# A change to a kernel

A Trainium2 kernel in Tile. Each change is traced through the code before it is run; then its result is given, and at the end why.

## The inputs

From the reference program:

~~~python
D_MODEL = 1024
BATCH = 1
SEQ = 128
DEPTH = 2
DEC_BATCH = 1
DEC_SEQ = 256
PAST_LEN = 128
GRID_W = 64
D_MIX = 1024
EPS = 1e-6
ROPE_THETA = 10000.0
NEG_INF = -1e30
N_MOD = 9
D_FF = 2816
QBLOCK = 128
H_A = 4
KV_A = 2
G_A = H_A // KV_A
HD_A = 64
WINDOW_A = 128
BLOCK_A = 128
H_B = 4
DK_B = 64
DV_B = 64
CHUNK_B = 16
H_C = 4
Q_LORA_C = 256
KV_LORA_C = 128
NOPE_C = 64
ROPE_C = 32
V_C = 64
POOL_WINDOWS = (2, 4, 8, 16)
POOL_GROUPS = 4
POOL_CH = 64
SPLIT_SIZES = (H_A * HD_A, KV_A * HD_A, KV_A * HD_A,
               H_B * DK_B, H_B * DV_B, H_B * DK_B, H_B * DK_B, H_B * DV_B,
               Q_LORA_C, KV_LORA_C, ROPE_C,
               POOL_GROUPS * POOL_CH)
SPLIT_POINTS = tuple(int(s) for s in np.cumsum(SPLIT_SIZES)[:-1])
D_IN = int(sum(SPLIT_SIZES))
kernel_name = "hybrid_prefix_diffusion_trunk_step"
~~~

The reference program's inputs, by name, type and shape:

~~~text
x_prompt: float32 [1, 128, 1024]
x_sample: float32 [1, 256, 1024]
c: float32 [1, 1024]
c_ctx: float32 [1024]
cache_attn_k: float32 [1, 2, 2, 128, 64]
cache_attn_v: float32 [1, 2, 2, 128, 64]
state_hgrn: float32 [1, 2, 2, 4, 64, 64]
cache_mla_ckv: float32 [1, 2, 128, 128]
cache_mla_krope: float32 [1, 2, 128, 32]
w_ada: float32 [2, 1024, 9216]
b_ada: float32 [2, 9216]
norm_sub: float32 [2, 3, 1024]
w_ffn_gate: float32 [2, 2, 1024, 2816]
w_ffn_up: float32 [2, 2, 1024, 2816]
w_ffn_down: float32 [2, 2, 2816, 1024]
w_in: float32 [2, 1024, 2464]
w_out: float32 [2, 1024, 1024]
attn_sink: float32 [2, 4]
hgrn_lb_logits: float32 [2, 2, 256]
hgrn_out_norm: float32 [2, 64]
mla_q_norm: float32 [2, 256]
mla_kv_norm: float32 [2, 128]
mla_w_uq: float32 [2, 256, 384]
mla_w_ukv: float32 [2, 128, 512]
pool_w: float32 [2, 4, 64, 64]
pool_scale: float32 [2, 256]
final_norm: float32 [1024]
~~~

## The kernel

This version passes the check below. Parts that the changes do not touch are left out, as marked.

~~~python
import numpy as np
import concourse.bass as bass
import concourse.tile as tile
from concourse import mybir
from concourse._compat import with_exitstack
F32 = mybir.dt.float32
F32R = mybir.dt.float32r
U8 = mybir.dt.uint8
AF = mybir.ActivationFunctionType
ALU = mybir.AluOpType
AX = mybir.AxisListType
PSUM = bass.MemoryType.PSUM
P = 128
D = 1024
KD = D // P
TP, TS = 128, 256
T = TP + TS
NL = 2
NF = 22
HF = NF // 2
EPS = 1e-6
NEG = -1e30
SIDE = [
    [("DVE", 0, 4, 7, 12), ("DVE", 0, 3, 13, 18), ("DVE", 0, 5, 19, 24), ("DVE", 0, 7, 25, 30), ("DVE", 0, 6, 31, 37),
     ("PE", 0, 2, 0, 9)],
    [("DVE", 0, 8, 2, 10), ("DVE", 1, 1, 11, 16), ("DVE", 1, 0, 17, 23), ("DVE", 1, 2, 24, 30), ("DVE", 1, 4, 31, 37)],
    [("DVE", 1, 3, 8, 13), ("DVE", 1, 7, 14, 19), ("DVE", 1, 6, 20, 26), ("DVE", 1, 5, 27, 34)],
    [("DVE", 1, 8, 1, 9)]]
BLOCKS = ("ff", "fb", "bg", "bq", "ckv", "cq", "aq", "akv", "dh", "bi")
HALVES = [(n, c) for n in BLOCKS for c in range(2)]
OUT_PARTS = ((4, 5, 6, 7), (2, 3, 0, 1))
LOGEXP = "natural_log_exp_and_others"
O1, O2 = 8, 8 + TP + 8
PADT = O2 + TS + 8
@with_exitstack
def trunk(ctx, tc, a):
    nc = tc.nc
    V, S, G, PE = nc.vector, nc.scalar, nc.gpsimd, nc.tensor
    const = ctx.enter_context(tc.tile_pool(name="const", bufs=1))
    sb = ctx.enter_context(tc.tile_pool(name="sb", bufs=1))
    ps = ctx.enter_context(tc.tile_pool(name="ps", bufs=1, space=PSUM))
    cnt = [0]
    def nm(s):
        cnt[0] += 1
        return f"{s}_{cnt[0]}"
    def dbank(s):
        return ps.tile([P, 512], F32, tag="d", name=nm(s), bufs=2)
    def bank(s):
        return ps.tile([P, 512], F32, tag="b", name=nm(s), bufs=2)
    def hbank(s):
        return ps.tile([P, 2, 512], F32, tag="hb", name=nm(s), bufs=1)
    def xbank(s):
        return ps.tile([P, 2, 512], F32, tag="xb", name=nm(s), bufs=1)
    NSLOT = {"H": 14, "M": 8, "S": 8}
    WIDTH = {"H": 2 * T, "M": 2 * T, "S": 512}
    def slot(grp, s, *shapes, dt=F32):
        t, o, out = sb.tile([P, WIDTH[grp]], dt, tag=grp, name=nm(s), bufs=NSLOT[grp]), 0, []
        for sh in shapes:
            n = int(np.prod(sh))
            v = t[:, o:o + n]
            if len(sh) == 2:
                v = v.rearrange("p (a b) -> p a b", a=sh[0])
            elif len(sh) == 3:
                v = v.rearrange("p (a b c) -> p a b c", a=sh[0], b=sh[1])
            out.append(v)
            o += n
        assert o <= WIDTH[grp], (s, o)
        return out if len(out) > 1 else out[0]
    def one(s, dt=F32):
        return sb.tile([P, T], dt, tag="one", name=nm(s), bufs=4)
    def tiny(grp, s, n):
        return sb.tile([P, 8], F32, tag="tiny" + grp, name=nm(s), bufs=7)[:, :n]
    def cload(name, shape):
        t = const.tile(list(shape), F32, tag="c_" + name, name="c_" + name)
        nc.sync.dma_start(out=t, in_=a[name])
        return t
    NX = T + 2
    hh = const.tile([P, KD, NX], F32R, tag="hh", name="hh")
    hl = const.tile([P, KD, NX], F32R, tag="hl", name="hl")
    cT = cload("cT", [P, KD, 2])
    cpad = const.tile([P, KD, 32], F32, tag="cpad", name="cpad")
    V.memset(cpad, 0.0)
    S.activation(cpad[:, :, 0:2], cT, AF.Silu)
    ones = const.tile([P, P], F32, tag="ones", name="ones")
    V.memset(ones, 1.0)
    epsb = const.tile([P, 1], F32, tag="epsb", name="epsb")
    V.memset(epsb, EPS)
    mods = [const.tile([P, 72, 2], F32, tag=f"mod{l}", name=f"mod{l}") for l in range(NL)]
    def load_w(src, s):
        t = sb.tile([P, 1024], F32, tag="raw", name=nm("raw" + s), bufs=5)
        n = src.shape[-1]
        nc.sync.dma_start(out=t[:, :n], in_=src)
        return t[:, :n]
    def ada_end(l, n, acc):
        row = sb.tile([P, 256], F32, tag="adarow", name=nm("adarow"), bufs=1)
        V.tensor_copy(row, acc[:, :256])
        tr = bank("adat")
        for j in range(2):
            PE.transpose(tr[:, j * P:(j + 1) * P], row[:, j * P:(j + 1) * P], ident)
        V.tensor_tensor(
            mods[l][:, n * 8:(n + 1) * 8, :].rearrange("p (g j) t -> p j g t", g=4),
            tr[:, :256].rearrange("p (j g t) -> p j g t", j=2, g=4)[:, :, :, 0:2],
            bada[:, l, n * 8:(n + 1) * 8].rearrange("p (g j) -> p j g", g=4).unsqueeze(3).to_broadcast([P, 2, 4, 2]),
            op=ALU.add)
    def ada_load(l, n, k):
        return load_w(a["w_ada"][l, k * P:(k + 1) * P, n * D:(n + 1) * D], "ada")
    def ada_pe(l, n):
        acc = bank("ada")
        for k in range(KD):
            t = ada_load(l, n, k)
            for g in range(4):
                PE.matmul(acc[32 * g:32 * g + 32, :256], cpad[:, k, :], t[:, g * 256:(g + 1) * 256],
                          start=(k == 0), stop=(k == KD - 1))
            yield
        ada_end(l, n, acc)
        yield
    requests = {}
    def requests_of():
        for v in range(2):
            for z in range(2):
                t = slot("S", "req", (512,))
                nc.sync.dma_start(out=t, in_=a["c"][v:v + 1, z * 512:(z + 1) * 512].to_broadcast([P, 512]))
                S.activation(t, t, AF.Silu)
                requests[v, z] = t
        yield
    def ada_dve(l, n):
        sums = sb.tile([P, KD, 2, 2], F32, tag="adasum", name=nm("adasum"), bufs=2)
        for k in range(KD):
            t = load_w(a["w_adaT"][l, n, k], "ada")
            for v in range(2):
                for z in range(2):
                    V.scalar_tensor_tensor(xbank("junk")[:, 0, :], t[:, z * 512:(z + 1) * 512], 1.0, requests[v, z],
                                           op0=ALU.mult, op1=ALU.mult, accum_out=sums[:, k, v, z:z + 1])
            if k == KD - 1:
                m = mods[l][:, n * 8:(n + 1) * 8, :]
                V.tensor_tensor(m, sums[:, :, :, 0], sums[:, :, :, 1], op=ALU.add)
                V.tensor_tensor(m, m, bada[:, l, n * 8:(n + 1) * 8].unsqueeze(2).to_broadcast([P, KD, 2]), op=ALU.add)
            yield
    def coef(l, s):
        m = mods[l]
        at = const.tile([P, KD, 2], F32, tag=f"A{l}{s}", name=f"A{l}{s}")
        V.scalar_tensor_tensor(
            at, m[:, (3 * s + 1) * 8:(3 * s + 2) * 8, :], 1.0,
            norms[:, l, s, :].unsqueeze(2).to_broadcast([P, KD, 2]), op0=ALU.add, op1=ALU.mult)
        return at, m[:, 3 * s * 8:(3 * s + 1) * 8, :]
    def gate(l, s):
        gt = const.tile([P, KD, 2], F32, tag=f"G{l}{s}", name=f"G{l}{s}")
        V.tensor_scalar(gt, mods[l][:, (3 * s + 2) * 8:(3 * s + 3) * 8, :], 1.0 if s == 1 else 0.5, None, op0=ALU.mult)
        return gt
    def split_w(raw, s):
        n = raw.shape[-1]
        hi = sb.tile([P, 1024], F32R, tag="hi", name=nm("hi" + s), bufs=5)[:, :n]
        lo = sb.tile([P, 1024], F32R, tag="lo", name=nm("lo" + s), bufs=4)[:, :n]
        S.activation(hi, raw, AF.Copy)
        V.tensor_tensor(lo, raw, hi, op=ALU.subtract)
        return hi, lo
    def weights(src, s):
        return split_w(load_w(src, s), s)
    def mm3(out, w, o, x, first, last):
        wh, wl = w[0][:, o:o + P], w[1][:, o:o + P]
        PE.matmul(out, wh, x[0], start=first, stop=False)
        PE.matmul(out, wh, x[1], start=False, stop=False)
        PE.matmul(out, wl, x[0], start=False, stop=last)
    def split_act(src, hi, lo):
        S.activation(hi, src, AF.Copy)
        V.tensor_tensor(lo, src, hi, op=ALU.subtract)
    def rstd_of(dst, acc, n):
        S.activation(dst, acc, AF.Ln, bias=epsb, scale=1.0 / n)
        S.activation(dst, dst, AF.Exp, scale=-0.5)
        return dst
    class Sumsq:
        def __init__(self, apart=0):
            self.n, self.apart = 0, apart
        def add(self, k):
            if self.n == 0:
                self.acc = one("ssq")
                S.activation(self.acc, x[k], AF.Square)
            else:
                sq = one("sq")
                S.activation(sq, x[k], AF.Square)
                if self.n < KD - self.apart:
                    (V if self.n == KD - 1 else G).tensor_tensor(self.acc, self.acc, sq, op=ALU.add)
                self.last = sq
            self.n += 1
        def end(self):
            b = bank("ms")
            PE.matmul(b[:, :T], ones, self.acc, start=True, stop=not self.apart)
            if self.apart:
                PE.matmul(b[:, :T], ones, self.last, start=False, stop=True)
            return rstd_of(sb.tile([P, T], F32, tag="rstd", name=nm("rstd"), bufs=1), b[:, :T], D)
    def log_exp():
        tc.keep_in_program_order(S.preload_act_table_set(LOGEXP))
    def act_table(f):
        tc.keep_in_program_order(S.preload_act_table(f))
    GROUPS = ((0, slice(0, TP)), (1, slice(TP, T)))
    def shift(bt):
        S.activation(hh[:, :, T:], bt, AF.Copy)
        V.tensor_tensor(hl[:, :, T:], bt, hh[:, :, T:], op=ALU.subtract)
    def scaled(k, at):
        for g, cs in GROUPS:
            S.activation(hh[:, k, cs], x[k][:, cs], AF.Copy, scale=at[:, k, g:g + 1])
            V.scalar_tensor_tensor(hl[:, k, cs], x[k][:, cs], at[:, k, g:g + 1], hh[:, k, cs],
                                   op0=ALU.mult, op1=ALU.subtract)
    def normed(dst, b, rstd, f, ps=slice(0, P)):
        sh = tiny("s", "sh", 2)
        V.tensor_copy(sh[ps], b[ps, T:NX])
        V.tensor_tensor(dst[ps], b[ps, :T], rstd[ps], op=ALU.mult)
        for g, cs in GROUPS:
            S.activation(dst[ps, cs], dst[ps, cs], f, bias=sh[ps, g:g + 1])
    def add_x(k, b, gt):
        for g, cs in GROUPS:
            V.scalar_tensor_tensor(x[k][:, cs], b[:, cs], gt[:, k, g:g + 1], x[k][:, cs], op0=ALU.mult, op1=ALU.add)
    def ffn(l, i, rstd, ab, nxt, side, hook=None):
        side = side()
        gt = None
        ssq = Sumsq(int(l == NL - 1 and i == 1))
        h = [None] * KD
        def hidden(k):
            t, xr = slot("M", "h", (2, T), dt=F32R), one("xr")
            at, bt = ab
            for g, cs in GROUPS:
                V.scalar_tensor_tensor(xr[:, cs], x[k][:, cs], at[:, k, g:g + 1], rstd[:, cs],
                                       op0=ALU.mult, op1=ALU.mult)
                S.activation(t[:, 0, cs], xr[:, cs], AF.Identity, bias=bt[:, k, g:g + 1])
                V.scalar_tensor_tensor(t[:, 1, cs], xr[:, cs], bt[:, k, g:g + 1], t[:, 0, cs],
                                       op0=ALU.add, op1=ALU.subtract)
            h[k] = (t[:, 0, :], t[:, 1, :])
        for half in range(2):
            act = []
            for fi in range(HF):
                f = half * HF + fi
                w = [weights(a["w_gu"][l, i, f, :, z * D:(z + 1) * D], "gu") for z in range(2)]
                bg, bu = dbank("g"), dbank("u")
                early = f < 4
                order = [(z, k) for z in range(2) for k in range(KD)]
                if f == 0:
                    order.sort(key=lambda zk: zk[1])
                for z, k in order:
                    mm3((bg, bu)[z][:, :NX if early else T], w[z], k * P,
                        (hh[:, k, :], hl[:, k, :]) if early else h[k], k == 0, k == KD - 1)
                g, u = one("g"), one("u")
                if early:
                    sh = tiny("s", "sh", 2)
                    normed(g, bg, rstd, AF.Silu)
                    V.tensor_copy(sh, bu[:, T:NX])
                    V.tensor_tensor(u, bu[:, :T], rstd, op=ALU.mult)
                    for q, cs in GROUPS:
                        V.scalar_tensor_tensor(u[:, cs], u[:, cs], sh[:, q:q + 1], g[:, cs], op0=ALU.add, op1=ALU.mult)
                    for k in range(f * KD // 4, (f + 1) * KD // 4):
                        hidden(k)
                else:
                    S.activation(g, bg[:, :T], AF.Silu)
                    V.tensor_tensor(u, g, bu[:, :T], op=ALU.mult)
                if fi % 2 == 0:
                    ah = slot("H", "ah", (2, T), dt=F32R)
                    al = slot("H", "al", (2, T), dt=F32R)
                act.append((ah[:, fi % 2, :], al[:, fi % 2, :]))
                split_act(u, *act[-1])
                if f == NF - 1:
                    log_exp()
                if hook and f == 2:
                    hook()
                side()
            if gt is None:
                gt = gate(l, 2 * i)
            for j in range(KD):
                b = dbank("dn")
                fi = 0
                for z, n in ((0, 6), (1, 5)):
                    src = a["w_dn"][l, i, half, j]
                    w = weights(src[:, :6 * P] if z == 0 else src[:, 6 * P:], "dn")
                    for o in range(n):
                        mm3(b[:, :T], w, o * P, act[fi], fi == 0, fi == HF - 1)
                        fi += 1
                add_x(j, b, gt)
                if half == 1:
                    nxt(j)
                    ssq.add(j)
                side()
        return ssq
    done = {}
    def wait(*keys):
        while any(k not in done for k in keys):
            yield None
    def run(streams):
        live = [[t0, i, g] for i, (t0, g) in enumerate(streams)]
        while live:
            live.sort(key=lambda e: e[:2])
            e = live[0]
            try:
                d = next(e[2])
            except StopIteration:
                live.pop(0)
                continue
            if d is None:
                later = [o[0] for o in live if o is not e]
                assert later, "streams wait for each other"
                e[0] = max(e[0], min(later)) + 0.01
            else:
                e[0] += d
    def attend(tg, q_of, k_of, v_of, scale, dst, sink=None):
        for blk in range(3):
            kts = [0] if blk == 0 else [1, 2, 3]
            nk = len(kts) * P
            sc = xbank("sc")
            for u in range(2):
                PE.matmul(sc[:, u, :nk], q_of(u, blk), k_of(u, blk), start=True, stop=True)
            if sink is not None and blk > 0:
                cs = slice(P, 2 * P) if blk == 1 else slice(0, P)
                V.tensor_tensor(sc[:, :, cs], sc[:, :, cs],
                                amask[:, blk - 1, :].unsqueeze(1).to_broadcast([P, 2, P]), op=ALU.add)
            mx, ng, sm = (tiny(tg, s, 2) for s in ("mx", "ng", "sm"))
            V.tensor_reduce(mx, sc[:, :, :nk], axis=AX.X, op=ALU.max)
            if sink is not None:
                V.scalar_tensor_tensor(ng, mx, -scale, nsink[:, sink[0], sink[1]], op0=ALU.mult, op1=ALU.min)
            else:
                V.tensor_scalar(ng, mx, -scale, None, op0=ALU.mult)
            p = slot("M", "p", (2, 3 * P))
            for u in range(2):
                S.activation(p[:, u, :nk], sc[:, u, :nk], AF.Exp, scale=scale, bias=ng[:, u:u + 1],
                             accum_out=sm[:, u:u + 1])
            if sink is not None:
                es = tiny(tg, "es", 2)
                V.tensor_tensor(es, ng, sinkb[:, sink[0], sink[1]], op=ALU.add)
# ... lines 325 to 327 left out
            for u in range(2):
                S.activation(p[:, u, :nk], p[:, u, :nk], AF.Copy, scale=sm[:, u:u + 1])
            yield 4.0
            pt = slot("M", "pt", (2, 3 * P))
            for u in range(2):
                tr = bank("tr")
                for i in range(len(kts)):
                    PE.transpose(tr[:, i * P:(i + 1) * P], p[:, u, i * P:(i + 1) * P], ident)
                S.activation(pt[:, u, :nk], tr[:, :nk], AF.Copy)
            bo = bank("po")
            for i, kt in enumerate(kts):
                for u in range(2):
                    PE.matmul(bo[64 * u:64 * u + 64, :P], v_of(u, kt), pt[:, u, i * P:(i + 1) * P],
                              start=(i == 0), stop=(i == len(kts) - 1))
            S.activation(dst(blk), bo[:, :P], AF.Copy)
            yield 2.5
    def mixers(l, rstd, gt, nxt):
# ... lines 345 to 347 left out
        def put(name, v):
            done[name] = True
            res[name] = v
        HELD = [j for j in OUT_PARTS[0] if j in (0, 1, 6, 7)]
        def finish(j, src):
            if j in HELD:
                hi, lo = hh[:, j, :T], hl[:, j, :T]
            else:
                t = slot("M" if j in (4, 5) else "H", "mix", (2, T), dt=F32R)
                hi, lo = t[:, 0, :], t[:, 1, :]
            split_act(src, hi, lo)
            mix[j] = (hi, lo)
            done["mix", j] = True
        lw = sb.tile([P, 1792], F32, tag="lw", name=nm("lw"), bufs=1)
        nc.sync.dma_start(out=lw, in_=a["lw"][l])
        wuq = lw[:, :1024].rearrange("p (c h n) -> p c h n", c=2, h=4)
        wuk = lw[:, 1024:1280].rearrange("p (c n) -> p c n", c=2)
        wuv = lw[:, 1280:1536]
        wpl = lw[:, 1536:].rearrange("p (c n) -> p c n", c=2)
        ssq = Sumsq()
        def dense():
            for n, (name, c) in enumerate(HALVES):
                b = dbank("in")
                w = weights(a["w_in"][l, n], "in")
                for k in range(KD):
                    mm3(b[:, :NX], w, k * P, (hh[:, k, :], hl[:, k, :]), k == 0, k == KD - 1)
                take[name](c, b)
                yield 4.0 if n < 6 else 6.84
            done["in"] = True
            for ph, ks in enumerate(OUT_PARTS):
                for jj in range(4):
                    for z in range(2):
                        j = 2 * jj + z
                        w = weights(a["w_out"][l, ph, jj, :, z * 512:(z + 1) * 512], "out")
                        b = dbank("out")
                        for n, k in enumerate(ks):
# ... lines 384 to 390 left out
        F = [slot("H", "F", (2, T)) for _ in range(2)]
# ... lines 392 to 397 left out
        def take_f(d):
            def f(c, b):
                normed(F[c][:, d, :], b, rstd, AF.Sigmoid)
            return f
        def take_g(c, b):
            g, t, sh = gb[c][:, 0, :], one("g"), tiny("s", "sh", 2)
            V.tensor_copy(sh, b[:, T:NX])
            V.tensor_tensor(t, b[:, :T], rstd, op=ALU.mult)
            for q, cs in GROUPS:
                S.activation(g[:, cs], t[:, cs], AF.Sigmoid, bias=sh[:, q:q + 1])
                V.scalar_tensor_tensor(g[:, cs], t[:, cs], sh[:, q:q + 1], g[:, cs], op0=ALU.add, op1=ALU.mult)
            if c == 1:
                log_exp()
                put("F", True)
        def take_bq(c, b):
            normed(gb[c][:, 1, :], b, rstd, AF.Identity)
            put(("bq", c), True)
        def take_bi(c, b):
            t = one("bi")
            normed(t, b, rstd, AF.Identity)
            if c == 0:
                res["vn"] = slot("H", "vn", (3, 256))
            bt = bank("vn")
            for i in range(3):
                PE.transpose(bt[:, i * P:(i + 1) * P], t[:, i * P:(i + 1) * P], ident)
            S.activation(res["vn"][:, :, c * P:(c + 1) * P], bt[:, :T].rearrange("p (i v) -> p i v", i=3), AF.Copy)
            if c == 1:
                done["vn"] = True
        def take_aq(c, b):
            normed(qa[:, c, :], b, rstd, AF.Identity)
            put(("aq", c), True)
        def take_akv(c, b):
            if c == 0:
                normed(ka[:, :T], b, rstd, AF.Identity)
                put("ak", True)
            else:
                av = one("av")
                normed(av, b, rstd, AF.Identity)
                put("av", av)
        def take_dh(c, b):
            dh, sh = slot("S", "dh", (PADT,)), tiny("s", "sh", 2)
            G.memset(dh, 0.0)
            V.tensor_copy(sh, b[:, T:NX])
            for g, cs in GROUPS:
                d = dh[:, O1:O1 + TP] if g == 0 else dh[:, O2:O2 + TS]
                V.tensor_tensor(d, b[:, cs], rstd[:, cs], op=ALU.mult)
                S.activation(d, d, AF.Identity, bias=sh[:, g:g + 1])
            put(("dh", c), dh)
# ... lines 446 to 462 left out
        def take_cq(c, b):
            if c == 0:
                res["cq"] = slot("M", "cq", (2, T))
            normed(res["cq"][:, c, :], b, rstd, AF.Identity)
            if c == 1:
                done["cq"] = True
        take = {"ff": take_f(0), "fb": take_f(1), "bg": take_g, "aq": take_aq, "akv": take_akv, "bq": take_bq, "bi": take_bi,
                "dh": take_dh, "ckv": take_ckv, "cq": take_cq}
        def halves(t, m):
            v = t.rearrange("p (b z m) -> p b z m", z=2, m=m)
            return v[:, :, 0, :], v[:, :, 1, :]
        def flat(t):
            return t.rearrange("p a b -> p (a b)")
        A, B = slice(P, 2 * P), slice(2 * P, 3 * P)
        Pt, St = slice(0, P), slice(P, T)
        def hgrn(c):
# ... lines 479 to 493 left out
            kd, near = slot("H", "kd", (T,), (2, 96))
            def products(b2, qe, ke, n, flip, at):
                for t3 in range(3):
                    for u in range(2):
                        us = slice(64 * u, 64 * u + 64)
                        for g in range(P // n):
                            o = at(t3, g ^ flip)
                            ks, ts = (t3 * P + n * z for z in (g, g ^ flip))
                            PE.matmul(b2[n * g:n * g + n, u, o:o + n], ke[us, ks:ks + n], qe[us, ts:ts + n],
                                      start=True, stop=True)
# ... lines 504 to 634 left out
        def mla():
# ... lines 636 to 647 left out
            def keys(c):
                out = []
                b = bank("kn")
                PE.matmul(b, wuk[:, c, :], ckv, start=True, stop=True)
                for u in range(2):
                    kc = slot("S", "kc", (512,))
                    V.tensor_copy(kc[kx, :], kr[kx, :])
                    S.activation(kc[:64, :], b[64 * u:64 * u + 64, :], AF.Copy)
                    out.append(kc)
                vc = slot("S", "vc", (4, P))
                b = bank("vc")
                for kt in range(4):
                    PE.matmul(b[:, kt * P:(kt + 1) * P], ckv[:, kt * P:(kt + 1) * P], wuv[:, c * P:(c + 1) * P],
                              start=True, stop=True)
                S.activation(flat(vc), b, AF.Copy)
                return out, vc
            kv = keys(0)
# ... lines 665 to 667 left out
            so = slot("M", "so", (2, T))
            bm = bank("qm")
            for c in range(2):
                S.activation(so[:, c, :], cq[:, c, :], AF.Square)
            V.tensor_tensor(so[:, 0, :], so[:, 0, :], so[:, 1, :], op=ALU.add)
            PE.matmul(bm[:, :T], ones, so[:, 0, :], start=True, stop=True)
            rstd_of(so[:, 0, :], bm[:, :T], 256)
            for c in range(2):
# ... lines 676 to 678 left out
            for c in range(2):
# ... lines 680 to 684 left out
                for u in range(2):
                    b = bank("uq")
                    for cc in range(2):
                        PE.matmul(b[:, :T], wuq[:, cc, 2 * c + u, :], cq[:, cc, :], start=(cc == 0), stop=(cc == 1))
                    S.activation(qc[:, u, :], b[:, :T], AF.Copy)
                rt = slot("S", "rt", (2, TS))
                V.tensor_tensor(rt[kx], qc[ky, :, TP:], trigC[ky, :].unsqueeze(1).to_broadcast([32, 2, TS]), op=ALU.mult)
# ... lines 692 to 694 left out
                yield 3.0
                yield from attend("M", lambda u, blk: qc[:96, u, blk * P:(blk + 1) * P],
                                  lambda u, blk: kc[u][:96, 0:P] if blk == 0 else kc[u][:96, P:],
                                  lambda u, kt: vc[:, kt, u * 64:(u + 1) * 64],
                                  96 ** -0.5, lambda blk: qc[:, 0, blk * P:(blk + 1) * P])
                finish(4 + c, qc[:, 0, :])
        def rope(dst):
            b = bank("rot")
            PE.matmul(b[:, :TS], rotm, dst[:, TP:T], start=True, stop=True)
            t = one("rr")[:, :TS]
            V.tensor_tensor(t, b[:, :TS], sinA, op=ALU.mult)
            V.tensor_tensor(dst[:, TP:T], dst[:, TP:T], cosA, op=ALU.mult)
            V.tensor_tensor(dst[:, TP:T], dst[:, TP:T], t, op=ALU.add)
        def attention():
# ... lines 709 to 716 left out
            yield from wait("av")
            bt = bank("vt")
            for i in range(3):
                PE.transpose(bt[:, i * P:(i + 1) * P], res["av"][:, i * P:(i + 1) * P], ident)
            S.activation(va[:, 0:3, :].rearrange("p i v -> p (i v)"), bt[:, :T], AF.Copy)
            G.dma_start(out=a["o_v"][l], in_=va[:, 0, :])
            yield 1.0
            for c in range(2):
                yield from attend("A", lambda u, blk: qa[64 * u:64 * u + 64, c, blk * P:(blk + 1) * P],
                                  lambda u, blk: ka[64 * u:64 * u + 64, 0:P] if blk == 0 else ka[64 * u:64 * u + 64, P:],
                                  lambda u, kt: va[:, kt, 64 * u:64 * u + 64],
                                  0.125, lambda blk: qa[:, c, blk * P:(blk + 1) * P],
                                  sink=(l, slice(2 * c, 2 * c + 2)))
            if 0 in HELD:
# ... lines 731 to 733 left out
        def pool(c):
            yield from wait(("dh", c))
            dh, d2, d3 = res["dh", c], slot("S", "d2", (PADT,)), slot("S", "d3", (PADT,))
            def win(dst, src, w, s):
                n0, n1 = w, PADT - w
                G.tensor_tensor(dst[:, n0:n1], src[:, n0 - s[0]:n1 - s[0]], src[:, n0 + s[1]:n1 + s[1]], op=ALU.add)
            def mean(t, u):
                us, ns = slice(64 * u, 64 * u + 64), slice(O1, O2 + TS)
                G.tensor_tensor(d2[us, ns], t[us, ns], invc[us, c, ns], op=ALU.mult)
                G.tensor_tensor(d2[us, ns], d2[us, ns], dh[us, ns], op=ALU.subtract)
            win(d2, dh, 1, (1, 0))
            win(d3, d2, 2, (1, 1))
            if c == 1:
                win(d2, d3, 4, (2, 2))
                win(d3, d2, 8, (4, 4))
            mean(d2, 0)
            mean(d3, 1)
            yield 8.0
            b = bank("pl")
            for o, n, r in ((O1, TP, 0), (O2, TS, TP)):
                PE.matmul(b[:, r:r + n], wpl[:, c, :], d2[:, o:o + n], start=True, stop=True)
            S.activation(dh[:, :T], b[:, :T], AF.Copy, scale=pscale[:, l, c:c + 1])
            yield from wait("in")
            finish(6 + c, dh[:, :T])
            yield 1.0
        run([(0.0, dense()), (0.0, hgrn(0)), (60.0, hgrn(1)), (0.0, attention()), (0.0, mla()),
             (0.0, pool(0)), (0.0, pool(1))])
        return ssq
    ident = cload("ident", [P, P])
    first = ada_pe(0, 1)
    for k in range(KD - 1):
        next(first)
    bada = cload("b_ada", [P, NL, 72])
    norms = cload("norm_sub", [P, NL, 3, KD])
    list(first)
    first = ada_pe(0, 0)
    x = []
    for k in range(KD):
        x.append(const.tile([P, T], F32, tag=f"x{k}", name=f"x{k}"))
        nc.sync.dma_start(out=x[k], in_=a["xT"][:, k, :])
        next(first)
    list(first)
    log_exp()
    at, bt = coef(0, 0)
    ssq = Sumsq()
    for k in range(KD):
        scaled(k, at)
        ssq.add(k)
    shift(bt)
    later = {}
    def load_later():
        for name, shape in (("final_norm", [P, KD]), ("blockones", [P, P]), ("rotm", [P, P]), ("cosA", [P, TS]),
                            ("sinA", [P, TS]), ("trigC", [P, TS]), ("amask", [P, 2, P]),
                            ("invc", [P, 2, PADT]), ("sink", [P, NL, 4]), ("lb_logits", [P, NL, 4]),
                            ("hgrn_norm", [P, NL]), ("q_norm", [P, NL, 2]), ("kv_norm", [P, NL]),
                            ("pool_scale", [P, NL, 2])):
            later[name] = cload(name, shape)
        bm, t = const.tile([P, 512], U8, tag="bmask", name="bmask"), slot("S", "bmf", (512,))
        nc.sync.dma_start(out=t, in_=a["bmask"])
        V.tensor_copy(bm, t)
        later["bmask"] = bm
    def lower_bounds():
        lbl = later["lb_logits"]
        def small(s):
            return const.tile([P, NL, 4], F32, tag=s, name=s)
        lbe, lb, lbc, ns = (small(s) for s in ("lbe", "lb", "lbc", "nsink"))
        lbm = const.tile([P, 4], F32, tag="lbm", name="lbm")
        V.tensor_tensor(lbm, lbl[:, 0, :], lbl[:, 1, :], op=ALU.max)
        V.tensor_tensor(lbe, lbl, lbm.unsqueeze(1).to_broadcast([P, NL, 4]), op=ALU.subtract)
        S.activation(lbe, lbe, AF.Exp)
        V.tensor_tensor(lbm, lbe[:, 0, :], lbe[:, 1, :], op=ALU.add)
        V.reciprocal(lbm, lbm)
        V.tensor_tensor(lbe, lbe, lbm.unsqueeze(1).to_broadcast([P, NL, 4]), op=ALU.mult)
        V.tensor_tensor(lb[:, 0, :], lbe[:, 0, :], lbe[:, 0, :], op=ALU.subtract)
        V.tensor_tensor(lb[:, 1, :], lbe[:, 0, :], lbe[:, 1, :], op=ALU.add)
        V.tensor_tensor(lb[:, 1, :], lb[:, 1, :], lbe[:, 0, :], op=ALU.subtract)
        V.tensor_scalar(lbc, lb, -1.0, 1.0, op0=ALU.mult, op1=ALU.add)
        V.tensor_scalar(lb, lb, 2.0 ** -62, None, op0=ALU.max)
        V.tensor_scalar(ns, later["sink"], -1.0, None, op0=ALU.mult)
        later.update(lb=lb, lbc=lbc, nsink=ns)
    def side(units):
        places = [[] for _ in range(NF + 2 * KD)]
        for by, l, n, p0, p1 in units:
            g = (ada_pe if by == "PE" else ada_dve)(l, n)
            for k in range(KD):
                places[p0 + k * (p1 + 1 - p0) // KD].append(g)
            if by == "PE":
                places[p1 + 1].append(g)
        first = min([NF] + [u[3] for u in units if u[0] == "DVE"])
        places[max(first - 2, 0)].insert(0, requests_of())
        todo = iter(places)
        def f():
            for g in next(todo):
                next(g)
        return f
    coefs = {}
    def coefs_of(l, s):
        if (l, s) not in coefs:
            coefs[l, s] = coef(l, s)
        return coefs[l, s]
    def before(l, s):
        def f(j):
            if l < NL:
                at, bt = coefs_of(l, s)
                if j == 0:
                    shift(bt)
                scaled(j, at)
        return f
    rstd = ssq.end()
    act_table(AF.Silu)
    ssq = ffn(0, 0, rstd, (at, bt), before(0, 1), lambda: side(SIDE[0]), load_later)
    lower_bounds()
    fnorm, bones, rotm, cosA, sinA, trigC, amask, invc = (later[s] for s in (
        "final_norm", "blockones", "rotm", "cosA", "sinA", "trigC", "amask", "invc"))
    sinkb, hnorm, qnorm, kvnorm, pscale = (later[s] for s in ("sink", "hgrn_norm", "q_norm", "kv_norm", "pool_scale"))
    bmask, lb, lbc, nsink = (later[s] for s in ("bmask", "lb", "lbc", "nsink"))
    for l in range(NL):
        if l > 0:
            rstd = ssq.end()
            act_table(AF.Silu)
            ssq = ffn(l, 0, rstd, coefs_of(l, 0), before(l, 1), lambda: side(SIDE[2]))
        gt = gate(l, 1)
        rstd = ssq.end()
        act_table(AF.Sigmoid)
        ssq = mixers(l, rstd, gt, before(l, 2))
        rstd = ssq.end()
        act_table(AF.Silu)
        ssq = ffn(l, 1, rstd, coefs_of(l, 2), before(l + 1, 0), lambda: side(SIDE[2 * l + 1]))
    rstd = ssq.end()
    for k in range(KD):
        if k % 2 == 0:
            y = slot("M", "y", (2, T))
        V.scalar_tensor_tensor(y[:, k % 2, :], x[k], fnorm[:, k:k + 1], rstd, op0=ALU.mult, op1=ALU.mult)
        if k % 2 == 1:
            nc.sync.dma_start(out=a["o_y"][:, k - 1:k + 1, :], in_=y)
_OUTS = {
    "o_y": (P, KD, T), "o_k": (NL, P, TP), "o_v": (NL, TP, P), "o_hgrn": (NL, 2, P, 2, 64),
    "o_ckv": (NL, P, TP), "o_kr": (NL, 32, TP),
}
def _swap_cols(w, n):
    return np.concatenate([w[..., n:], w[..., :n]], axis=-1)
def _tables():
    f32 = np.float32
    def angles(dim):
        n = dim // 4
        inv = f32(10000.0) ** (-np.arange(n, dtype=f32) / f32(n))
        t = np.arange(TS)
        return np.concatenate([(t // 64).astype(f32)[:, None] * inv, (t % 64).astype(f32)[:, None] * inv], axis=1)
    c = {}
    ang = angles(64).T
    c["cosA"] = np.tile(np.cos(ang), (4, 1))
    c["sinA"] = np.tile(np.concatenate([-np.sin(ang), np.sin(ang)]), (2, 1))
    ang = angles(32).T
    c["trigC"] = np.concatenate([np.zeros((64, TS)), np.tile(np.cos(ang), (2, 1)), -np.sin(ang), np.sin(ang)])
    i = np.arange(P)
    c["ident"] = np.eye(P)
    c["rotm"] = (i[:, None] == (i[None, :] ^ 32))
    c["blockones"] = (i[:, None] // 64 == i[None, :] // 64)
    c["amask"] = np.stack([np.where(i[None, :] <= i[:, None], 0, NEG), np.where(i[None, :] >= i[:, None], 0, NEG)], 1)
    inv = np.zeros((P, 2, PADT))
    for g, w in enumerate((2, 4, 8, 16)):
        for o, n in ((O1, TP), (O2, TS)):
            t = np.arange(n)
            cnt = np.clip(t - w // 2 + w, 0, n) - np.clip(t - w // 2, 0, n)
            inv[64 * (g % 2):64 * (g % 2) + 64, g // 2, o:o + n] = f32(1) / cnt.astype(f32)
    c["invc"] = inv
    c = {k: np.ascontiguousarray(v, dtype=f32) for k, v in c.items()}
    xr = i[:, None] % 32 ^ i[None, :32]
    near = [np.tile((xr >> n) == 1, (1, 3)) for n in range(1, 5)]
    own = (i[:, None] // 32 == i[None, :] // 32) & (i[:, None] != i[None, :])
    c["bmask"] = np.concatenate(near + [own], axis=1).astype(f32)
    return c
def _layout(x_prompt, x_sample, c, c_ctx, cache_attn_k, cache_attn_v, state_hgrn, cache_mla_ckv, cache_mla_krope,
            w_ada, b_ada, norm_sub, w_ffn_gate, w_ffn_up, w_ffn_down, w_in, w_out, attn_sink, hgrn_lb_logits,
            hgrn_out_norm, mla_q_norm, mla_kv_norm, mla_w_uq, mla_w_ukv, pool_w, pool_scale, final_norm):
    d = {}
    d["xT"] = np.concatenate([x_prompt[0], x_sample[0]]).reshape(T, KD, P).transpose(2, 1, 0)
    d["cT"] = np.stack([c_ctx, c[0]]).reshape(2, KD, P).transpose(2, 1, 0)
    d["w_ada"] = w_ada
    d["w_adaT"] = w_ada.reshape(NL, D, 9, KD, P).transpose(0, 2, 3, 4, 1)
    d["c"] = np.stack([c_ctx, c[0]])
    d["b_ada"] = b_ada.reshape(NL, 72, P).transpose(2, 0, 1)
    d["norm_sub"] = norm_sub.reshape(NL, 3, KD, P).transpose(3, 0, 1, 2)
    d["final_norm"] = final_norm.reshape(KD, P).T
    gu = np.stack([w_ffn_gate, w_ffn_up], axis=2).reshape(NL, 2, 2, KD, P, NF, P)
    d["w_gu"] = gu.transpose(0, 1, 5, 4, 2, 3, 6).reshape(NL, 2, NF, P, 2048)
    dn = w_ffn_down.reshape(NL, 2, 2, HF, P, KD, P)
    d["w_dn"] = dn.transpose(0, 1, 2, 5, 4, 3, 6).reshape(NL, 2, 2, KD, P, HF * P)
    sp = dict(zip(("aq", "ak", "av", "bq", "bi", "ff", "fb", "bg", "cq", "ckv", "ckr", "dh"),
                  np.split(w_in, np.cumsum([256, 128, 128, 256, 256, 256, 256, 256, 256, 128, 32])[:11], axis=2)))
    aq = sp["aq"].reshape(NL, D, 4, 64)[:, :, [0, 2, 1, 3]].reshape(NL, D, 256)
    kr = np.concatenate([sp["ckv"][..., 64:], sp["ckr"], _swap_cols(sp["ckr"], 16)], axis=2)
    def tr(*ws):
        w = np.concatenate(ws, axis=2).reshape(NL, KD, P, -1, P)
        return list(w.transpose(3, 0, 2, 1, 4).reshape(-1, NL, P, 1024))
    cols = {"ff": (sp["ff"],), "fb": (sp["fb"],), "bg": (sp["bg"],), "bq": (sp["bq"],), "aq": (aq,),
            "akv": (sp["ak"], sp["av"]), "ckv": (sp["ckv"], kr), "cq": (sp["cq"],), "dh": (sp["dh"],), "bi": (sp["bi"],)}
    cols = {n: tr(*ws) for n, ws in cols.items()}
    d["w_in"] = np.stack([cols[n][c] for n, c in HALVES], axis=1)
    wo = w_out.reshape(NL, 16, 64, D)
    wo = np.concatenate([wo[:, [0, 2, 1, 3]], wo[:, 4:]], axis=1).reshape(NL, KD, P, 4, 2, P)
    wo = wo.transpose(0, 3, 2, 4, 1, 5)
    d["w_out"] = np.stack([wo[:, :, :, :, list(ks)] for ks in OUT_PARTS], axis=1).reshape(NL, 2, 4, P, 1024)
    d["sink"] = np.broadcast_to(attn_sink[:, [0, 2, 1, 3]], (P, NL, 4))
    d["lb_logits"] = hgrn_lb_logits.reshape(NL, 2, 2, P).transpose(3, 0, 1, 2).reshape(P, NL, 4)
    d["hgrn_norm"] = np.concatenate([hgrn_out_norm, hgrn_out_norm], axis=1).T
    d["q_norm"] = mla_q_norm.reshape(NL, 2, P).transpose(2, 0, 1)
    d["kv_norm"] = mla_kv_norm.T
    uq = mla_w_uq.reshape(NL, 2, P, 4, 96)
    uq = np.concatenate([uq, _swap_cols(uq[..., 64:], 16)], axis=-1).transpose(0, 2, 1, 3, 4).reshape(NL, P, 1024)
    ukv = mla_w_ukv.reshape(NL, P, 4, 128)
    uk, uv = ukv[..., :64].reshape(NL, P, 256), ukv[..., 64:].reshape(NL, P, 256)
    pw = np.zeros((NL, 2, 2, 64, 2, 64), pool_w.dtype)
    for u in range(2):
        pw[:, :, u, :, u, :] = pool_w.reshape(NL, 2, 2, 64, 64)[:, :, u]
    d["lw"] = np.concatenate([uq, uk, uv, pw.reshape(NL, 2, P, P).transpose(0, 2, 1, 3).reshape(NL, P, 256)], axis=2)
    d["pool_scale"] = pool_scale.reshape(NL, 2, P).transpose(2, 0, 1)
    d["kcT"] = cache_attn_k[0].transpose(0, 1, 3, 2).reshape(NL, P, P)
# ... lines 952 to 960 left out
def kernel(**inputs):
# ... lines 962 to 967 left out
    for name, v in laid.items():
        v = np.ascontiguousarray(v)
        arrays["in_" + name] = v
        aps[name] = nc.dram_tensor("in_" + name, v.shape, mybir.dt.from_np(v.dtype), kind="ExternalInput").ap()
    for name, shape in _OUTS.items():
        aps[name] = nc.dram_tensor(name, shape, F32, kind="ExternalOutput").ap()
# ... lines 974 to 979 left out
    st = r["o_hgrn"].reshape(1, NL, 2, 2, 64, 2, 64).transpose(0, 1, 5, 2, 3, 4, 6).reshape(1, NL, 2, 4, 64, 64)
    ckv = r["o_ckv"].transpose(0, 2, 1)[None]
    kr = r["o_kr"].transpose(0, 2, 1)[None]
    out = (y[None, :TP], y[None, TP:], k, v, st, ckv, kr)
    return tuple(np.ascontiguousarray(o) for o in out)
~~~

## The check

Each version is built for the chip and then run in the instruction-level simulator with its race detector on. The run must end, and the outputs must be finite and agree with the reference within bounds. A version can fail by a data race, a semaphore race, a deadlock, NaN or inf, wrong values, a read of memory that it has not written, or a refusal by the build. The simulator fills memory that was never written with NaN and refuses most reads of bytes that still belong to an earlier tile. Tile gives a tile its slot at its first write; tiles of one tag take their slots in the order in which the code first writes them, while other ready work may be reordered; a deadlock over slots is found when the kernel is built.

## Change 1, to the kernel above

~~~diff
--- before.py
+++ after.py
@@ -22,10 +22,11 @@
 NEG = -1e30
 SIDE = [
     [("DVE", 0, 4, 7, 12), ("DVE", 0, 3, 13, 18), ("DVE", 0, 5, 19, 24), ("DVE", 0, 7, 25, 30), ("DVE", 0, 6, 31, 37),
-     ("PE", 0, 2, 0, 9)],
+     ("PE", 0, 2, 3, 9)],
     [("DVE", 0, 8, 2, 10), ("DVE", 1, 1, 11, 16), ("DVE", 1, 0, 17, 23), ("DVE", 1, 2, 24, 30), ("DVE", 1, 4, 31, 37)],
     [("DVE", 1, 3, 8, 13), ("DVE", 1, 7, 14, 19), ("DVE", 1, 6, 20, 26), ("DVE", 1, 5, 27, 34)],
     [("DVE", 1, 8, 1, 9)]]
+NB = 3
 BLOCKS = ("ff", "fb", "bg", "bq", "ckv", "cq", "aq", "akv", "dh", "bi")
 HALVES = [(n, c) for n in BLOCKS for c in range(2)]
 OUT_PARTS = ((4, 5, 6, 7), (2, 3, 0, 1))
@@ -92,7 +93,7 @@
         nc.sync.dma_start(out=t[:, :n], in_=src)
         return t[:, :n]
     def ada_end(l, n, acc):
-        row = sb.tile([P, 256], F32, tag="adarow", name=nm("adarow"), bufs=1)
+        row = sb.tile([P, 256], F32, tag="adarow", name=nm("adarow"), bufs=2)
         V.tensor_copy(row, acc[:, :256])
         tr = bank("adat")
         for j in range(2):
@@ -210,7 +211,7 @@
     def add_x(k, b, gt):
         for g, cs in GROUPS:
             V.scalar_tensor_tensor(x[k][:, cs], b[:, cs], gt[:, k, g:g + 1], x[k][:, cs], op0=ALU.mult, op1=ALU.add)
-    def ffn(l, i, rstd, ab, nxt, side, hook=None):
+    def ffn(l, i, rstd, ab, nxt, side, hook=None, given=()):
         side = side()
         gt = None
         ssq = Sumsq(int(l == NL - 1 and i == 1))
@@ -229,10 +230,13 @@
             act = []
             for fi in range(HF):
                 f = half * HF + fi
-                w = [weights(a["w_gu"][l, i, f, :, z * D:(z + 1) * D], "gu") for z in range(2)]
-                bg, bu = dbank("g"), dbank("u")
                 early = f < 4
                 order = [(z, k) for z in range(2) for k in range(KD)]
+                if f < len(given):
+                    (bg, bu), order = given[f], []
+                else:
+                    w = [weights(a["w_gu"][l, i, f, :, z * D:(z + 1) * D], "gu") for z in range(2)]
+                    bg, bu = dbank("g"), dbank("u")
                 if f == 0:
                     order.sort(key=lambda zk: zk[1])
                 for z, k in order:
@@ -258,7 +262,7 @@
                 split_act(u, *act[-1])
                 if f == NF - 1:
                     log_exp()
-                if hook and f == 2:
+                if hook and f == 4:
                     hook()
                 side()
             if gt is None:
@@ -760,26 +764,59 @@
              (0.0, pool(0)), (0.0, pool(1))])
         return ssq
     ident = cload("ident", [P, P])
-    first = ada_pe(0, 1)
-    for k in range(KD - 1):
-        next(first)
     bada = cload("b_ada", [P, NL, 72])
     norms = cload("norm_sub", [P, NL, 3, KD])
-    list(first)
-    first = ada_pe(0, 0)
-    x = []
+    log_exp()
+    x = [const.tile([P, T], F32, tag=f"x{k}", name=f"x{k}") for k in range(KD)]
+    at, bt = const.tile([P, KD, 2], F32, tag="A00", name="A00"), mods[0][:, 0:8, :]
+    bada1 = const.tile([P, 8], F32, tag="bada1", name="bada1")
+    V.tensor_scalar(bada1, bada[:, 0, 8:16], 1.0, None, op0=ALU.add)
+    hb0, xb0 = hbank("first"), xbank("first")
+    given = [(dbank("g"), dbank("u")), (hb0[:, 0, :], hb0[:, 1, :]), (xb0[:, 0, :], xb0[:, 1, :])]
+    ssq = Sumsq()
+    rstds = []
+    def part_sums(k):
+        acc = bank("ada")
+        for h in range(2):
+            t = load_w(a["w_ada0"][k, h], "ada")
+            for g in range(4):
+                PE.matmul(acc[32 * g:32 * g + 32, :256], cpad[:, 4 * h + g, :], t[:, g * 256:(g + 1) * 256],
+                          start=(h == 0), stop=(h == 1))
+        row = sb.tile([P, 256], F32, tag="adarow", name=nm("adarow"), bufs=2)
+        S.activation(row, acc[:, :256], AF.Copy)
+        return row
+    def part_ends(k, row):
+        tr = bank("adat")
+        for z in range(2):
+            PE.transpose(tr[:, z * P:(z + 1) * P], row[:, z * P:(z + 1) * P], ident)
+        m = sb.tile([P, 2, 2], F32, tag="adam", name=nm("adam"), bufs=2)
+        V.tensor_reduce(m, tr[:, :256].rearrange("p (z g t) -> p z t g", z=2, g=4)[:, :, 0:2, :], axis=AX.X, op=ALU.add)
+        V.tensor_scalar(at[:, k, :], m[:, 0, :], bada1[:, k:k + 1], norms[:, 0, 0, k:k + 1], op0=ALU.add, op1=ALU.mult)
+        scaled(k, at)
+        V.tensor_scalar(bt[:, k, :], m[:, 1, :], bada[:, 0, k:k + 1], None, op0=ALU.add)
+        S.activation(hh[:, k, T:], bt[:, k, :], AF.Copy)
+        V.tensor_tensor(hl[:, k, T:], bt[:, k, :], hh[:, k, T:], op=ALU.subtract)
+    def part_x(k):
+        nc.sync.dma_start(out=x[k], in_=a["xT"][:, k, :])
+        ssq.add(k)
+    row = part_sums(0)
+    part_x(0)
+    part_x(1)
+    part_ends(0, row)
     for k in range(KD):
-        x.append(const.tile([P, T], F32, tag=f"x{k}", name=f"x{k}"))
-        nc.sync.dma_start(out=x[k], in_=a["xT"][:, k, :])
-        next(first)
-    list(first)
-    log_exp()
-    at, bt = coef(0, 0)
-    ssq = Sumsq()
-    for k in range(KD):
-        scaled(k, at)
-        ssq.add(k)
-    shift(bt)
+        if k + 1 < KD:
+            row = part_sums(k + 1)
+        for j in range(2 * k + 2, min(2 * k + 4, KD)):
+            part_x(j)
+        if k == 3:
+            rstds.append(ssq.end())
+            act_table(AF.Silu)
+        w = weights(a["w_gu0"][k], "gu")
+        for f in range(NB):
+            if f == NB // 2 and k + 1 < KD:
+                part_ends(k + 1, row)
+            for z in range(2):
+                mm3(given[f][z][:, :NX], w, (2 * f + z) * P, (hh[:, k, :], hl[:, k, :]), k == 0, k == KD - 1)
     later = {}
     def load_later():
         for name, shape in (("final_norm", [P, KD]), ("blockones", [P, P]), ("rotm", [P, P]), ("cosA", [P, TS]),
@@ -839,9 +876,7 @@
                     shift(bt)
                 scaled(j, at)
         return f
-    rstd = ssq.end()
-    act_table(AF.Silu)
-    ssq = ffn(0, 0, rstd, (at, bt), before(0, 1), lambda: side(SIDE[0]), load_later)
+    ssq = ffn(0, 0, rstds[0], (at, bt), before(0, 1), lambda: side(SIDE[0]), load_later, given)
     lower_bounds()
     fnorm, bones, rotm, cosA, sinA, trigC, amask, invc = (later[s] for s in (
         "final_norm", "blockones", "rotm", "cosA", "sinA", "trigC", "amask", "invc"))
@@ -910,6 +945,8 @@
     d["xT"] = np.concatenate([x_prompt[0], x_sample[0]]).reshape(T, KD, P).transpose(2, 1, 0)
     d["cT"] = np.stack([c_ctx, c[0]]).reshape(2, KD, P).transpose(2, 1, 0)
     d["w_ada"] = w_ada
+    a0 = w_ada[0, :, :2 * D].reshape(2, 4, P, 2, KD, P)[:, :, :, ::-1]
+    d["w_ada0"] = a0.transpose(4, 0, 2, 1, 3, 5).reshape(KD, 2, P, 1024)
     d["w_adaT"] = w_ada.reshape(NL, D, 9, KD, P).transpose(0, 2, 3, 4, 1)
     d["c"] = np.stack([c_ctx, c[0]])
     d["b_ada"] = b_ada.reshape(NL, 72, P).transpose(2, 0, 1)
@@ -917,6 +954,7 @@
     d["final_norm"] = final_norm.reshape(KD, P).T
     gu = np.stack([w_ffn_gate, w_ffn_up], axis=2).reshape(NL, 2, 2, KD, P, NF, P)
     d["w_gu"] = gu.transpose(0, 1, 5, 4, 2, 3, 6).reshape(NL, 2, NF, P, 2048)
+    d["w_gu0"] = gu[0, 0, :, :, :, :NB].transpose(1, 2, 3, 0, 4).reshape(KD, P, NB * 256)
     dn = w_ffn_down.reshape(NL, 2, 2, HF, P, KD, P)
     d["w_dn"] = dn.transpose(0, 1, 2, 5, 4, 3, 6).reshape(NL, 2, 2, KD, P, HF * P)
     sp = dict(zip(("aq", "ak", "av", "bq", "bi", "ff", "fb", "bg", "cq", "ckv", "ckr", "dh"),
~~~

### Trace

1. The hunks in order:
- SIDE[0]: the PE unit for n=2 now starts at place 3. NB = 3 is new.
- ada_end: tag adarow goes to bufs=2.
- ffn: new argument `given`. For f < 3 it uses the supplied PSUM views with an empty `order`, and allocates neither weights nor dbanks.
- Hook: moves from f == 2 to f == 4.
- Prologue: rewritten with `part_sums`, `part_ends`, `part_x`. Touches tags b, d, hb, xb, raw, hi, lo, adarow, adam, one, rstd, and consts A00 and bada1; writes mods[0] columns 0:8, hh and hl.
- The old ssq.end and act_table calls before ffn go, and rstds[0] is passed.
- _layout: adds w_ada0 and w_gu0.

2. SIDE. `places[p0 + k * (p1 + 1 - p0) // KD]` with 3 and 9 gives 3,3,4,5,6,7,8,9 for k=0..7, and place 10 gets the end call. That is nine `next` calls against nine yields. The `side()` at f=10 is the eleventh call, index 10, and `gate(l, 2 * i)` comes after it. So mods[0] columns 16:24 are written before they are read.

3. Layout of w_ada0. Rows reshape to (h, g, p) and columns to (n, k, c), with n reversed, so z=0 is scale and z=1 is shift. The transpose gives (k, h, p, g, z, c), hence column g*256 + z*128 + c. The matmul uses `cpad[:, 4 * h + g, :]` with `t[:, g * 256:...]`, and the D row is (4h+g)*128+p. Both sides name the same rows.

4. The sum. acc partition 32g+t holds the partial of group g, for t = 0,1. Each transpose puts it at column 32g+t of block z. `"p (z g t) -> p z t g"` gives t=32, is sliced to 2, and reduces over g. m is [P,2,2], matching the output. Scale is `(m + (b+1)) * norm`, with bada columns 8:16, as `coef` computes it. Shift adds bada column k. Values agree apart from rounding.

5. Do the partial-sum starts clear one another? With h=0, each g starts in its own quadrant 32g of the bank; h=1 adds there. The Trainium skill's PSUM page says first_mm clears the bank only over the quadrants written, so the four groups stay apart.

6. w_gu0. gu[0,0] restricted to NB is (z, KD, P, NB, P); the transpose gives (k, p, f, z, c). Column (2f+z)*128 matches `(2 * f + z) * P`; the last slice is 640:768, inside 768 columns and inside the 1024-wide raw, hi and lo tiles.

7. PSUM capacity: d 2, b 2, hb 2, xb 2, eight banks. `given` holds both d tiles, hb and xb, each view one 2 KiB bank; NX=386 fp32 fits. Each group starts at k=0 and ends at k=7. Does another start hit one of those banks in between? The prologue's other PE outputs are all tag b. None does.

8. Tag b slots in order: acc0, tr0, acc1, tr1, ... acc4, ms, tr4, acc5. acc(k+1) is released by the ACT copy to row; tr(k) by the tensor_reduce. For k=3, ms takes the slot of tr3, whose reader came in iteration 2. tr4 takes acc4's slot, already copied. Each wait looks backward in code.

9. Could a slot be held for ever later? xb is next written by `xbank("junk")` from place 7; the last read of xb0 is in f=2, earlier in code. dbanks at f=3 need those of f=0, already consumed. hb returns only in the mixers. The PE unit holds one b bank over places 3..10, while ffn itself uses tag d. No cycle.

10. Reads before writes: x. part_x(0) and part_x(1) come first; iteration k loads 2k+2 and 2k+3. `part_ends(k + 1)` reads x[k+1]: x1 at k=0, x4 at k=3 (loaded at k=1), x7 at k=6 (loaded at k=2). All adds are done at k=2, so n reaches 8 before `ssq.end()` at k=3; the range there is empty.

11. hh and hl. Iteration k's matmuls read columns 0:386 of row k. `part_ends(k)` writes 0:384 through `scaled` and T: directly, and runs in iteration k-1 at f=1, or before the loop for k=0. f=3 of ffn reads all eight rows, all complete. `before(0,1)` overwrites them only in the second half.

12. at and bt in `hidden`: A00 is filled for every k, and bt is mods[0] 0:8. Columns 8:16 of mods[0] are never written now. Who reads them? Only coef(0,0), which is no longer called; `coefs_of(l, 0)` is called only for l > 0 and `before(l + 1, 0)` starts at layer 1. No reader remains.

13. adarow: row k+1 is transposed in iteration k before row k+2 is made; two slots suffice. adam has two. Tag one: the accumulator plus rotating squares in four slots. rstd has one slot, released after the first ffn before the next `end`.

14. Operand legality. tensor_reduce has one PSUM input in three free dimensions. tensor_scalar with bada1 and norms takes two [P,1] fp32 pointer scalars, one dtype. GpSimd still adds only SBUF tiles. F32R operands are written by ACT and VectorE as before.

15. Activation tables. Silu on cpad precedes `log_exp()`; Copy, Square, Ln and Exp follow, then `act_table(AF.Silu)` after the Exp. ffn's first Silu is later. Both preloads are kept in program order.

16. Hook at f=4. `requests_of` sits at place 5 and takes four S slots; bmf takes one of eight, and is released by its copy. The first reader of `later` is lower_bounds, after ffn. Nothing inside this ffn needs those constants.

17. Space in bytes per partition. Printed constants: hh+hl 24704, x 12288, mods 1152, invc 3264, cos+sin+trig 3072, amask 1024, cpad 1024, five 512-byte tiles 2560, bada 576, norms 192, A and G 768, small ones about 500: about 51100. sb: H 43008, M 24576, S 16384, one 6144, raw 20480, hi 20480, lo 16384, lw 7168, adarow 2048, rstd 1536, adasum 256, tiny about 700, adam 64: about 159200. Together about 210300 against about 212800. Growth is 1024 + about 100, leaving about 2.4 KB. Mixer lines left out could hold further small tags, so this is close but fits on the printed lines.

18. Names: `w` is unused when `order` is empty; `ssq` in part_x is read before it is rebound; the kernel loop declares every laid array, so both new inputs exist.

19. Weighing: no fault was found. The riskiest access is the long hold of all d, hb and xb banks, closed by f=0..2 consuming them before f=3's dbanks and place 7's junk tile. The remaining doubt is the space margin and unseen lines. The forecast is a pass.

Verdict before the run: it passes the check (chance of passing: 87 in 100).

### Result

The version passed the check.

## Why change 1 passed

A near version read memory that it had not written, or went out of bounds:

~~~text
RuntimeError: Attempt to read data for sbuf tensor mod0_75 (id: 12) accessed memory that's uninitialized
~~~

From that version to this one:

~~~diff
--- before.py
+++ after.py
@@ -23,5 +23,5 @@
 SIDE = [
     [("DVE", 0, 4, 7, 12), ("DVE", 0, 3, 13, 18), ("DVE", 0, 5, 19, 24), ("DVE", 0, 7, 25, 30), ("DVE", 0, 6, 31, 37),
-     ("PE", 0, 2, 3, 11)],
+     ("PE", 0, 2, 3, 9)],
     [("DVE", 0, 8, 2, 10), ("DVE", 1, 1, 11, 16), ("DVE", 1, 0, 17, 23), ("DVE", 1, 2, 24, 30), ("DVE", 1, 4, 31, 37)],
     [("DVE", 1, 3, 8, 13), ("DVE", 1, 7, 14, 19), ("DVE", 1, 6, 20, 26), ("DVE", 1, 5, 27, 34)],
~~~

The place nearest to breaking is the PE unit of `SIDE[0]`, which writes `mods[0]` columns 16:24 for `gate(l, 2 * i)`. In `ffn`, `side()` runs once per `f`, so indices 0 to 10 come in the first half. `gt = gate(l, 2 * i)` follows index 10 directly.

With `("PE", 0, 2, 3, 9)`, `places[p0 + k * (p1 + 1 - p0) // KD]` gives 3,3,4,5,6,7,8,9, and `places[p1 + 1]` is 10. The ninth `next` runs `ada_end`, which writes the columns in the last call before the gate.

With `("PE", 0, 2, 3, 11)` the loads fall at 3 to 10 and the end at 12. Index 11 is already the first `dn` step, so `gate` reads columns 16:24 before any write. The message names `mod0_75` as uninitialized. The message names no instruction, but `gate` is the only printed reader of `mods[0]` that this line leaves ahead of its write.

The deciding rule comes from the code and the message: Tile orders conflicting accesses in the order traced, so a read traced ahead of the first write of its bytes gets no wait for that write and no data. The other new risk, three tags of PSUM (d, hb and xb) held by `given`, closes because f=0 to 2 read them before `dbank` at f=3 and `xbank("junk")` from place 7.

On a chip. No chip run of this version is shown, and a pass in the simulator leaves that open.

The trace in hindsight. Step 2 decided it: nine `next` calls, the end at place 10, `side()` index 10 just before `gate(l, 2 * i)`. That is the same line whose variant failed. Step 19 named the PSUM hold as riskiest, but step 2 had already closed the tighter spot, which has no spare place. Step 9's "hb returns only in the mixers" rests on left-out lines, as no printed line outside the new prologue calls `hbank`. Step 17's total, recounted as about 210,300 of about 212,800 bytes, also left unseen tags open; the pass settles that the build found space and no slot cycle.

To carry over. When work is spread over numbered side places, compute the place of its final write, including the extra `p1 + 1` call, and compare it with the index of the last `side()` call traced before the first reader.
